# Modulated transformer block: attention beside convolution, then a gated convolutional FFN

A Trainium2 kernel in Tile, and a series of changes to it. Each change is traced through the code, then its result is given.

The kernel works through a list of weight slots: input projection, output projection, FFN up and FFN down. Each slot loads a weight piece into a `raw` tile, ScalarE and VectorE split it into an F32R `hi` and `lo` part two slots ahead, and TensorE multiplies both parts into PSUM tiles made by `bank`, of which there are eight. Between the slots, tasks registered with `at` run by slot number and class: modulation columns and gates, attention, convolution, norms and evacuations. In the `x` phase, half slots for the FFN down product stand between the up slots; `evac_sum` takes their sums out and a joining step combines them later. Tile derives the waits between engines, and slots of a tag are given out in the order of the code's first writes.

## The inputs

The reference program's inputs, by name, type and shape:

~~~text
x: float32 [1, 256, 2048]
c: float32 [1, 2048]
w_ada: float32 [1, 2048, 12288]
b_ada: float32 [1, 12288]
norm1_g: float32 [1, 2048]
w_in: float32 [1, 2048, 6144]
q_norm_g: float32 [1, 128]
k_norm_g: float32 [1, 128]
conv_w: float32 [1, 3, 1024]
conv_b: float32 [1, 1024]
attn_out_g: float32 [1, 1024]
conv_out_g: float32 [1, 1024]
w_out: float32 [1, 2048, 2048]
norm2_g: float32 [1, 2048]
w_ffn_up: float32 [1, 2048, 11264]
ffn_conv_w: float32 [1, 3, 11264]
ffn_conv_b: float32 [1, 11264]
w_ffn_down: float32 [1, 5632, 2048]
~~~

## The kernel

This version passes the check below. Parts that the changes do not touch are left out, as marked.

~~~python
from contextlib import ExitStack
import concourse.bass as bass
import concourse.tile as tile
from concourse import mybir
from concourse.masks import make_identity
from concourse._compat import with_exitstack
F32 = mybir.dt.float32
F32R = mybir.dt.float32r
AF = mybir.ActivationFunctionType
ALU = mybir.AluOpType
AX = mybir.AxisListType
P = 128
D = 2048
S = 256
NK = D // P
ATT = 1024
HD = 128
NH = 8
DFF = 5632
EPS = 1e-6
SCALE = HD ** -0.5
NEG = -1e30
SH1, SC1, G1, SH2, SC2, G2 = range(6)
CFG = {'plan': [['a', 0, 6], ['b', 0, 6],
          ['x', [6, 7, 8, 9, 10, 11, 12, 13, 14, 15, 16, 17, 18, 19, 20, 21],
           [[0, 1, 2, 3], [4, 5, 6, 7], [8, 9, 10, 11]], [[0, 'A'], [1, 'A'], [0, 'B'], [1, 'B']],
           [[0, 1, 2, 3], [0, 1, 2, 3], [1, 3], [1, 3], [1, 3], [1, 3], [0, 0, 1, 1, 2, 2, 3, 3], [1, 3], [1, 3],
            [1, 3], [1, 3], [0, 0, 1, 1, 2, 2, 3, 3], [1, 3], [1, 3], [1, 3], [1, 3]]]],
 'last': 12,
 'gate_rows': [32, 36, 38, 42, 44, 46, 54, 56, 58, 60, 62, 66, 74, 78, 82, 86],
 'unit_act': [0, 1, 2, 3, 4, 5, 6, 7],
 'join': [[-8, -6], [4, 6]],
 'ada': [[0, 2, 256, False, 0, 5], [2, 0, 2048, False, 26, 22], [5, 0, 2048, False, 40, 32],
         [0, 8, 512, True, 11, 12], [3, 8, 512, False, 55, 7], [4, 0, 1024, False, 23, 22], [0, 4, 512, True, 4, 6],
         [0, 12, 512, False, 17, 4], [1, 4, 512, False, 3, 7], [4, 12, 512, False, 67, 8], [1, 8, 1024, False, 9, 8],
         [1, 2, 256, True, 1, 2], [4, 8, 512, False, 64, 8], [3, 0, 1024, False, 46, 10]],
 'bufs': [42, 6, 6, 3, 3],
 'turns': [['c', 0, 2], ['v', 0, 2], ['g', 0, 2], ['x', 0, 2], ['q', 0, 2], ['q', 2, 4], ['c', 2, 4], ['k', 0, 4],
           ['g', 2, 4], ['x', 2, 4], ['x', 4, 8], ['v', 2, 4], ['g1', 4, 8], ['k1', 4, 8], ['v0', 4, 8], ['c', 4, 8],
           ['g0', 4, 8], ['v1', 4, 8], ['q1', 4, 8], ['q0', 4, 16], ['k0', 4, 8], ['k0', 8, 16], ['v0', 8, 16],
           ['q1', 8, 12], ['q1', 12, 16], ['k1', 8, 16], ['v1', 8, 16], ['c0', 8, 16], ['x0', 8, 16], ['g0', 8, 16],
           ['x1', 8, 16], ['c1', 8, 16], ['g1', 8, 16]],
 'fill': [[3, 12]],
 'fill_at': [0, 14, 11],
 'tr3': 0,
 'keep': {},
 'taps': [1, 0, 22],
 'sslag': 1,
 'split': 8,
 'heads': [2, 8, 8, 4, 5, 5, 4, 4],
 'head_steps': [1, 1, 2, 3, 5],
 'conv': [[1, 3, 3, 3, 5, 8, 8, 8], [1, 2, 3, 2, 2, 3, 5, 5]],
 'qk': [[3, 5], [3, 7]],
 'norms': [52, 55],
 'x1': 47,
 'fcols': 14,
 'vload': 17,
 'slag': [[1, 3], [2, 5]],
 'hold': [1, 1, 0],
 'evac': [1, 1, 1],
 'sq': [5, 8, 2],
 'tr': [4, 7, 3],
 'part': 2,
 'up': [0, 1, 3],
 'gate': [7, 8, 14, 15],
 'cls': {'add': 2,
         'h2_rest': 1,
         'att_n': 1,
         'qk_norm': 0,
         'out_norm': 0,
         'cols': -1,
         'conv_q': 0,
         'att_q': -1,
         'up_gate': 2,
         'hold_a': 2,
         'spread': 1,
         'conv_m': 0,
         'ffn_cols': 0,
         'h_chunks': 1,
         'evac_a': 2,
# ... lines 81 to 93 left out
         'att_o': 2,
         'gate_down': -1,
         'conv_g': 2,
         'conv_c': -1,
         'evac_in': 0,
         'qk_root': 0,
         'evac_out': -1,
         'bias': -1,
         'add_bias': -1,
         'up_silu': 2,
         'ss_cols': -1,
         'sum_rows': 1,
         'evac_sum': -1,
         'join_load': 1,
         'join_sum': 2},
 'up0': [[1, 2, 4], [0, 3, 4], [0, 2, 2], [1, 3, 5], [4, 5, 8], [6, 7, 9]],
 'la': 2,
 'near': 3,
 'h2_wide': 12,
 'direct': 4,
 'spill': [8, 3],
 'back': [2, 3, 8, 9],
 'x_first': [1, 2, 3, 4, 6, 8, 9, 10, 11, 12, 13, 14, 18, 20, 21, 22, 26, 27, 30, 31, 34, 37, 42, 43, 44, 45, 47, 48,
             49, 50, 51, 53, 56, 60, 61, 62, 65, 66, 67, 69, 74, 80, 82],
 'h_act': True,
 'h_lag': 0,
 'hi_late': [1, 2, 3, 9, 11, 12, 17, 18, 19, 20, 22, 23, 28, 30, 31, 39, 42, 44, 45, 47, 49, 51, 53, 54, 56, 57, 59,
             61, 65, 66, 70, 71, 72, 76, 77, 78, 79, 80, 82, 83],
 'first_hi': True,
 'cut': [4, 4, 4, 4, 4],
 'fold': 3,
 'twos': [],
 'part_lead': [4, 3, 2],
 'far': None,
 'sums_lead': 2,
 'sums_after': True}
@with_exitstack
def tile_block(
    ctx: ExitStack,
    tc: tile.TileContext,
    x, c, w_ada, b_ada, norm1_g, w_in, q_norm_g, k_norm_g, conv_w, conv_b,
    attn_out_g, conv_out_g, w_out, norm2_g, w_up, fcw, fcb, w_down, out,
):
    nc = tc.nc
    mm = nc.tensor.matmul
    act = nc.scalar.activation
    V = nc.vector
    const = ctx.enter_context(tc.tile_pool(name="const", bufs=1))
    sb = ctx.enter_context(tc.tile_pool(name="sb", bufs=1))
    ps = ctx.enter_context(tc.tile_pool(name="ps", bufs=1, space=bass.MemoryType.PSUM))
    ctx.enter_context(tc.manual_schedule())
    def bank(name):
        return ps.tile([P, 512], F32, tag="b", bufs=8, name=name)
    N_T2K, N_T1K, N_RAW, N_HL, N_T4K = CFG["bufs"]
    def t2k(name, dt=F32):
        return sb.tile([P, 512], dt, tag="t2k", bufs=N_T2K, name=name)
    def t1k(name, dt=F32):
        return sb.tile([P, 256], dt, tag="t1k", bufs=N_T1K, name=name)
    def small(n, name):
        return sb.tile([P, n], F32, tag="small", bufs=16, name=name, padded_shape=[P, 32])
    def t4k(name, dt=F32):
        return sb.tile([P, 1024], dt, tag="t4k", bufs=N_T4K, name=name)
    def rows(t, srcs, queue):
        at = 0
        for src, r in srcs:
            queue.dma_start(t[at:at + r, :], src)
            at += r
    def by_p(v):
        return v.rearrange("(r p) -> r p", p=P)
# ... lines 163 to 166 left out
    ident = const.tile([P, P], F32, name="ident")
    make_identity(nc, ident)
    ones = const.tile([P, P], F32, name="ones")
    nc.vector.memset(ones, 1.0)
    onesr = const.tile([P, P], F32R, name="onesr")
    V.tensor_copy(onesr, ones)
    mask = const.tile([P, P], F32, name="mask")
# ... lines 174 to 176 left out
    maskb, identb = (const.tile([P, P], mybir.dt.bfloat16, name=n) for n in ("maskb", "identb"))
# ... lines 178 to 180 left out
    def to_cols(v, n, name):
        p = bank("pv_" + name)
        nc.tensor.transpose(p[:, :n], v[:n, :], ident[:n, :n])
        t = const.tile([P, n], F32, name=name)
        act(t, p[:, :n], AF.Copy)
        return t
    def rsqrt_a(ss, n, scale):
        m, t = small(n, "rsm"), small(n, "rst")
        V.tensor_scalar(m, ss, scale, EPS, op0=ALU.mult, op1=ALU.add)
        act(t, m, AF.Sqrt)
        return m, t
    def rsqrt_b(r, m, t):
        V.reciprocal(out=r, in_=t)
        V.scalar_tensor_tensor(out=t, in0=r, scalar=-0.5, in1=r, op0=ALU.mult, op1=ALU.mult)
        V.tensor_tensor(out=t, in0=t, in1=m, op=ALU.mult)
        V.scalar_tensor_tensor(out=r, in0=t, scalar=1.5, in1=r, op0=ALU.add, op1=ALU.mult)
    def rsqrt(r, ss, n, scale):
        rsqrt_b(r, *rsqrt_a(ss, n, scale))
    pending, ready = [], []
    def want(issue, key=None):
        pending.append((issue, key))
    def load_next():
        if not pending:
            return
        issue, key = pending.pop(0)
# ... lines 206 to 208 left out
        t = sb.tile([P, 4, 512], F32, tag="raw", bufs=N_RAW, name="raw")
        issue(t)
        ready.append((key, t))
    def take(key):
        n = [k for k, _ in ready].index(key)
        return ready.pop(n)[1]
    def w_load(w, k0, nk, cols):
        def issue(t):
            if len(cols) == 1:
                a, n = cols[0]
                nc.sync.dma_start(
                    t[:, :nk, :n], w[0, k0 * P:(k0 + nk) * P, a:a + n].rearrange("(k p) f -> p k f", p=P))
            else:
                at = 0
                for a, n in cols:
                    nc.sync.dma_start(
                        t[:, :nk, at:at + n],
                        w[0, k0 * P:(k0 + nk) * P, a:a + n].rearrange("(k p) f -> p k f", p=P))
                    at += n
        return issue
    splits, halfway = [], []
    held = []
    def weight_sums(n):
        t = take(("w", n))
        V.tensor_tensor(out=t[:, 1::2], in0=t[:, 1:3], in1=t[:, 3:4].to_broadcast([P, 2, 512]), op=ALU.add)
        V.tensor_tensor(out=t[:, 2], in0=t[:, 1], in1=t[:, 2], op=ALU.add)
        V.tensor_tensor(out=t[:, 0], in0=t[:, 0], in1=t[:, 2], op=ALU.add)
        held.append(t)
    def split_hi(i, gate=None):
        half = slots[i][1]
        t = held.pop(0) if half == "B" else take(("w", i))
        n = {"A": 3, "B": 4}.get(half, half)
        if gate is not None:
            w = t[:, :n]
            V.tensor_tensor(out=w, in0=w, in1=gB[gate].unsqueeze(1).to_broadcast([P, n, 512]), op=ALU.mult)
        hi = sb.tile([P, 4, 512], F32R, tag="hi", bufs=N_HL, name="hi")
        act(hi[:, :n], t[:, :n], AF.Copy)
        halfway.append((t, hi, n))
    def split_lo():
        t, hi, n = halfway.pop(0)
        lo = sb.tile([P, 4, 512], F32R, tag="lo", bufs=N_HL, name="lo")
        V.tensor_tensor(out=lo[:, :n], in0=t[:, :n], in1=hi[:, :n].bitcast(F32), op=ALU.subtract)
        splits.append((hi, lo))
        load_next()
    csil = const.tile([P, NK], F32, name="csil")
    crep = const.tile([P, NK, 32], F32, name="crep")
    A1 = const.tile([P, NK], F32, name="A1")
    B1 = const.tile([P, NK], F32, name="B1")
    A2 = const.tile([P, NK], F32, name="A2")
    B2 = const.tile([P, NK], F32, name="B2")
    class Ada:
        def __init__(self, part, c0, n, pe):
            self.part, self.c0, self.n, self.pe = part, c0, n, pe
            self.rows = 2048 // n
            self.tiles = NK // self.rows
            self.nch = n // P
            self.acc = None
            self.two = []
        def want(self, r):
            a = self.part * D + self.c0 * P
            k0 = r * self.rows
            def issue(t):
                nc.sync.dma_start(self.view(t), w_ada[0, k0 * P:(k0 + self.rows) * P, a:a + self.n]
                                  .rearrange("(k p) f -> p k f", p=P))
            return issue
        def home(self):
            what = f"ada{self.part}_{self.c0}"
            self.acc = sb.tile([P, 4, 512], F32, tag="raw", bufs=N_RAW, name=what).rearrange("p a b -> p (a b)")
            nc.gpsimd.memset(self.acc, 0.0)
            a = self.part * D + self.c0 * P
            nc.gpsimd.dma_start(self.acc[0:1, :], b_ada[0:1, a:a + self.n])
        def view(self, t):
            return t.rearrange("p a b -> p (a b)").rearrange("p (k f) -> p k f", f=self.n)
        def consume(self, r):
            t = self.view(take((self, r)))
            if r == 0 and self.acc is None:
                what = f"ada{self.part}_{self.c0}"
                self.acc = (bank(what) if self.pe else t4k(what) if self.n > 512 else t2k(what))[:, :self.n]
            for j in range(self.rows):
                i = self.rows * r + j
                if self.pe:
                    q = 32 * (j % 4)
                    mm(self.acc[q:q + 32, :], crep[:, i, :], t[:, j, :],
                       start=(r == 0 and j < 4), stop=(r == self.tiles - 1 and j >= self.rows - 4),
                       tile_position=(0, q))
                elif i == 0 and self.n <= 1024:
                    V.tensor_scalar(self.acc, t[:, j, :], csil[:, i:i + 1], None, op0=ALU.mult)
                else:
                    V.scalar_tensor_tensor(out=self.acc, in0=t[:, j, :], scalar=csil[:, i:i + 1],
                                           in1=self.acc, op0=ALU.mult, op1=ALU.add)
            load_next()
        def gate(self):
            return self.part in (G1, G2)
        def evac(self):
            if self.pe:
                ev = t2k(f"adae{self.part}_{self.c0}")[:, :self.n]
                act(ev, self.acc, AF.Copy)
                self.acc = ev
        def sum_rows(self):
            p = bank(f"adab{self.part}")
            for j in range(4):
# ... lines 310 to 314 left out
            for j in range(4):
                nc.gpsimd.dma_start(gsum[self.part == G2:(self.part == G2) + 1, 512 * j:512 * j + 512],
                                    r[32 * j:32 * j + 1, :])
        def spread(self):
            i = int(self.part == G2)
            nc.gpsimd.dma_start(self.acc, gsum[i:i + 1, :].to_broadcast([P, D]))
            for f in range(4):
                gB[self.part, f] = self.acc[:, 512 * f:512 * f + 512]
        def cols(self, bare=False):
            m = self.nch
            z = small(8, "adaz")[:, :m]
# ... lines 326 to 349 left out
    gsum = nc.dram_tensor("gate_sums", (2, D), F32, kind="Internal").ap()
    gB = {}
    slots, tasks, extra = [], {}, {}
    def at(i, f, *a):
        tasks.setdefault(i, []).append((CFG["cls"].get(f.__name__, 0), f, a))
# ... lines 355 to 359 left out
    QK = ["q0", "k0", "v0", "q1", "k1", "v1"]
    CV = ["c0", "x0", "g0", "c1", "x1", "g1"]
    COL = {"q0": 0, "q1": 1, "k0": 2, "k1": 3, "v0": 4, "v1": 5, "g0": 6, "g1": 7, "c0": 8, "c1": 9,
           "x0": 10, "x1": 11}
    def halves(v):
        return v[:, :256], v[:, 256:]
    def mm_tok(key, hi, lo, kts, nk, first, last, by_t=False, halves=False):
        if first:
            mainp[key] = [bank(f"m{key}{t}") for t in range(3 if halves else 2)]
# ... lines 369 to 414 left out
    for i, (fs, k) in enumerate(turns):
        def near(f, d):
            u = uses[f]
            n = u.index(i) + d
            return 0 <= n < len(u) and abs(u[n] - i) <= CFG["keep"].get(f, CFG["near"])
        def go(hi, lo, fs=fs, k=k, new=[not near(f, -1) for f in fs], end=[not near(f, 1) for f in fs]):
            m = 4 // len(fs)
            for h, f in enumerate(fs):
                mm_tok(f, hi[:, h::len(fs)], lo[:, h::len(fs)], [hT[k + j] for j in range(m)], m, new[h], end[h])
        def go_first(hi, lo, fs=fs, end=[not near(f, 1) for f in fs]):
            for f in fs:
                mainp[f] = [bank(f"m{f}{t}") for t in range(2)]
# ... lines 427 to 440 left out
    N_IN = len(slots)
    mixT = {}
    x1, x1T = {}, {}
    ss2 = const.tile([P, 4, 2], F32, name="ss2")
    rAC = {}
    def load_x():
        for t in range(2):
            for f in range(4):
                x1[t, f] = t2k(f"x1_{t}{f}")
                nc.sync.dma_start(x1[t, f], x[0, t * P:(t + 1) * P, f * 512:(f + 1) * 512])
    def evac_a(f):
        done.add("ea")
        for t in range(2):
            y = t2k(f"y{f}{t}")
            V.scalar_tensor_tensor(out=y, in0=mainp["A", f][t], scalar=rAC["A"][:, t:t + 1], in1=gB[G1, f],
                                   op0=ALU.mult, op1=ALU.mult)
            V.tensor_tensor(out=x1[t, f], in0=y, in1=x1[t, f], op=ALU.add)
    ya = {}
    def hold_a(f):
        assert ("A", f) in done
        for t in range(2):
            ya[t, f] = t2k(f"y{f}{t}")
            act(ya[t, f], mainp["A", f][t], AF.Copy, scale=rAC["A"][:, t:t + 1])
# ... lines 464 to 472 left out
    def sq_out(f):
        assert f"ev{f}" in done
        done.add(f"sq{f}")
        for t in range(2):
            act(t2k("x1s"), x1[t, f], AF.Square, accum_out=ss2[:, f, t:t + 1])
    def rows_of(t, f):
        return out[0, t * P:(t + 1) * P, f * 512:(f + 1) * 512]
    def spill(f):
        assert f"sq{f}" in done and f"tr{f}" in done
        for t in range(2):
            nc.scalar.dma_start(rows_of(t, f), x1.pop((t, f)))
    def unspill(f):
        for t in range(2):
            x1[t, f] = t2k(f"x1_{t}{f}")
            nc.sync.dma_start(x1[t, f], rows_of(t, f))
# ... lines 488 to 498 left out
    def ss_part():
        assert {"sq0", "sq1", "sq2"} <= done
        done.add("part")
        V.tensor_reduce(out=ss2[:, 3], in_=ss2[:, :3].rearrange("p f t -> p t f"), axis=AX.X, op=ALU.add)
        V.tensor_scalar(ss2[:, 3], ss2[:, 3], 1.0 / D, EPS, op0=ALU.mult, op1=ALU.add)
        act(small(2, "pre"), ss2[:, 3], AF.Sqrt)
# ... lines 505 to 507 left out
        def go(hi, lo, part=part, f=f, k=k, tf=n == len(seq) - 1):
            mm_tok((part, f), hi, lo, [mixT[k + j] for j in range(4)], 4, k % 8 == 0, k % 8 == 4, tf, (part, f) == ("C", 3))
            if k % 8 == 4:
                done.add((part, f))
# ... lines 512 to 522 left out
    N_OUT = len(slots)
    h2T, gT, zp = {}, {}, {}
    nrm = {}
    def evac_c(f):
# ... lines 527 to 530 left out
        y = [t2k(f"z{f}{t}") for t in range(2)]
        def one(t, s, i):
            V.scalar_tensor_tensor(out=y[t][:, s], in0=g[i][:, :s.stop - s.start], scalar=r[:, t:t + 1], in1=gB[G1, f][:, s],
                                   op0=ALU.mult, op1=ALU.mult)
# ... lines 535 to 539 left out
        def root(t, i):
            V.scalar_tensor_tensor(out=m[:, t:t + 1], in0=q[:, i:i + 1], scalar=1.0 / D, in1=ss2[:, 3, t:t + 1],
                                   op0=ALU.mult, op1=ALU.add)
            act(nrm["t"][:, t:t + 1], m[:, t:t + 1], AF.Sqrt)
# ... lines 544 to 551 left out
    def diag(t):
        r = nrm["r"][:, t:t + 1]
        rsqrt_b(r, nrm["m"][:, t:t + 1], nrm["t"][:, t:t + 1])
        nrm["d", t] = t1k("n2d")[:, :P]
        V.tensor_scalar(nrm["d", t], ident, r, None, op0=ALU.mult)
# ... lines 557 to 571 left out
    def h2_rest(ks):
        h2_chunks(ks, rB[0])
# ... lines 574 to 608 left out
    def pair(t):
        return t.rearrange("p (k t) -> p k t", k=2)
# ... lines 611 to 615 left out
    for f in range(4):
        at(N_OUT + CFG["spill"][0] + f * CFG["spill"][1], spill, f)
    def conv3(b, y, w, bias, i, taps):
        for j in range(2):
            s = slice(j * 256, j * 256 + 256)
# ... lines 621 to 633 left out
    ub, uy = {}, {}
    def up_sum(grp, one):
        new = grp not in ub
        if one:
# ... lines 638 to 655 left out
        else:
            for a, b in zip(ub[grp], c):
                V.tensor_tensor(out=a, in0=a, in1=b, op=ALU.add)
        del zp[grp]
    def up_conv(grp):
        uy[grp] = [t2k(f"uy{grp}") for _ in range(2)]
        for w in range(2):
            conv3(ub[grp][w], uy[grp][w], fcols[:3], fcols[3], w * 44 + 2 * grp, CFG["taps"][1] if grp < CFG["taps"][2] else 0)
        del ub[grp]
    def up_silu(grp):
        act(uy[grp][0], uy[grp][0], AF.Silu)
# ... lines 667 to 676 left out
    def part_hi(grp, half):
        g = gS[grp] if half == "B" else gW[grp]
        rounded[grp] = t2k(f"gh{grp}", F32R)
        act(rounded[grp], g, AF.Copy)
    def part_lo(grp, half):
# ... lines 682 to 685 left out
        if half == "A":
            gA[grp] = v[0], v[3], v[2]
        elif half == "B":
            gU[grp] = v[3], v[1], v[2], v[0]
        else:
            for j in range(2):
                gT[2 * grp + j] = (hi[:, j * 256:(j + 1) * 256], lo[:, j * 256:(j + 1) * 256])
    def up_gate(grp):
        g, u = uy.pop(grp)
        V.tensor_tensor(out=g, in0=g, in1=u, op=ALU.mult)
        gW[grp] = g
    dacc = {}
    gated = {}
    def fold(f):
        return f >= CFG["fold"]
    def evac_down(f):
        assert f"gd{f}" in done
        for t in range(2):
            y = t2k(f"d{f}{t}")
            w = 256 if f == 3 and t == 1 else 512
            for h in range(0, 512, w):
# ... lines 707 to 710 left out
                else:
                    V.tensor_tensor(out=y[:, s], in0=p[:, :w], in1=gB[G2, f][:, s], op=ALU.mult)
                    V.tensor_tensor(out=y[:, s], in0=y[:, s], in1=x1[t, f][:, s], op=ALU.add)
                nc.sync.dma_start(rows_of(t, f)[:, s], y[:, s])
    def gate_down(f):
        done.add(f"gd{f}")
        for t in range(2):
            V.tensor_tensor(out=dacc[t, f], in0=dacc[t, f], in1=gB[G2, f], op=ALU.mult)
            V.tensor_tensor(out=x1[t, f], in0=dacc[t, f], in1=x1[t, f], op=ALU.add)
    scr = nc.dram_tensor("down_sums", (2, 8, P, 512), F32, kind="Internal").ap()
# ... lines 721 to 733 left out
    def join_load(cp):
        joined[cp] = [t2k("ju") if (cp, j) in summed else None for j in range(8)]
        for j, y in enumerate(joined[cp]):
            if y is not None:
                nc.sync.dma_start(y, scr[cp, j])
    def join_sum(cp):
        p2, q3, p1, q4, q7, q6, q5, x22 = joined.pop(cp)
        sub, add = ALU.subtract, ALU.add
        if p1 is not None:
            for o, x, y, f in ((q6, q6, p1, sub), (p2, p2, p1, add), (q7, q6, q7, sub), (q6, q6, q5, sub),
                               (q4, q4, q7, sub), (q7, q7, q5, sub), (q3, q3, q6, add)):
                V.tensor_tensor(out=o, in0=x, in1=y, op=f)
            if x22 is None:
                x22 = q7
            else:
# ... lines 749 to 751 left out
    STD = {(0, 0): 0, (0, 1): 1, (1, 0): 3, (1, 1): 7}
    USE = {"s": (0, 1, 3, 7), "A": (0, 1, 2), "B": (3, 4, 5, 6)}
    def down_std(seg, cp, grp, ends):
        def go(hi, lo):
            for low in (False, True):
                for k in range(2):
                    for n in range(2):
                        for t in range(2):
                            j = STD[t, n]
                            key = seg, cp, j
                            a, b = (v[:, t * P:(t + 1) * P] for v in gT[2 * grp + k])
                            if low:
                                mm(bank_of(key), a, lo[:, 2 * k + n], start=False, stop=j in ends and k == 1)
                            else:
                                mm(bank_of(key), a, hi[:, 2 * k + n], start=key not in begun, stop=False)
                                begun.add(key)
                                mm(bank_of(key), b, hi[:, 2 * k + n], start=False, stop=False)
        return go
    def down_unit(seg, cp, grp, half, ends):
        def go(hi, lo):
            st = (gU if half == "B" else gA)[grp]
            for low in (False, True):
                for n, j in enumerate(USE[half]):
                    key, (a, b) = (seg, cp, j), st[n]
                    if low:
                        mm(bank_of(key), a, lo[:, n], start=False, stop=j in ends)
                    else:
                        mm(bank_of(key), a, hi[:, n], start=key not in begun, stop=False)
                        begun.add(key)
                        mm(bank_of(key), b, hi[:, n], start=False, stop=False)
        return go
    def bank_of(key):
        seg, cp, j = key
        m = mainp.setdefault(("U", seg, cp), {})
        if j not in m:
            m[j] = bank(f"u{j}")
        return m[j]
    UNITS = {grp for ph in CFG["plan"] if ph[0] == "x" for batch in ph[2] for grp in batch}
    def pair_w(grp, cp, half=None):
        def issue(t):
            if half == "A":
                w = w_down[0, :, cp * 1024:(cp + 1) * 1024]
                nc.sync.dma_start(t[:, :2].rearrange("p a b -> p (a b)"), w[2 * grp * P:(2 * grp + 1) * P])
                nc.sync.dma_start(t[:, 2], w[(2 * grp + 1) * P:(2 * grp + 2) * P, :512])
                return
            nc.sync.dma_start(t.rearrange("p (k h) f -> p k (h f)", k=2),
                              w_down[0, 2 * grp * P:(2 * grp + 2) * P, cp * 1024:(cp + 1) * 1024]
                              .rearrange("(k p) f -> p k f", p=P))
        return issue
    cut = [CFG["split"]]
    UP_SLOTS, LATE = [], set()
    def up_slots(grp, ka, kb, one, hold, between=None):
        for k in range(ka, kb, 4):
            def go(hi, lo, k=k):
                if k == ka:
                    zp[grp] = [bank(f"z{grp}_{ft}") for ft in range(4)]
                begins, ends = k == ka, k + 4 == kb
                order = [(j, ft) for j in range(4) for ft in range(4)]
                if kb - ka == NK and (begins or ends):
                    order = [(j, ft) for ft in range(4) for j in range(4)]
                if one:
                    for j in range(4):
                        for ft in range(4):
                            o, a = zp[grp][ft][:, :256], slice(ft * P, (ft + 1) * P)
                            for w, v in ((hi, 0), (hi, 1), (lo, 0)):
                                mm(o, w[:, j, a], h2T[k + j][:, v * 256:v * 256 + 256],
                                   start=begins and j == 0 and w is hi and not v,
                                   stop=ends and j == 3 and w is lo)
                    return
                wide = [e + (1,) for e in order]
                low = [e + (0,) for e in order]
                if begins and ends:
                    run = wide[:4] + low + wide[4:]
                elif begins or between or not ends and k // 4 % 2 == 0:
                    run = wide + low
                else:
                    run = low + wide
                for j, ft, w in run:
                    late = run[-1][2] == 0
                    if w:
                        mm(zp[grp][ft], hi[:, j, ft * P:(ft + 1) * P], h2T[k + j],
                           start=begins and j == 0, stop=ends and j == 3 and not late)
                    else:
                        mm(zp[grp][ft][:, :256], lo[:, j, ft * P:(ft + 1) * P], h2T[k + j][:, :256],
                           start=False, stop=ends and j == 3 and late)
            UP_SLOTS.append(len(slots))
            slots.append((w_load(w_up, k, 4, [(grp * 256, 256), (DFF + grp * 256, 256)]), 4, go))
            if k + 4 == kb:
                at(len(slots), up_sum, grp, one)
            if between:
                between(k // 4)
        if kb == NK:
            lag = CFG["up0"][grp] if grp < len(CFG["up0"]) else [0, 1, 1] if grp == 21 else CFG["up"]
            for n, f in zip(lag, (up_conv, up_silu, up_gate)):
                at(UP_SLOTS[-1] + 1 + hold + n, f, grp)
    def half_slot(seg, cp, half, grp, end):
        n = len(slots)
        if not cp:
            ls, lh, ll = CFG["part_lead"]
            if half == "A":
                at(n - ls, part_s, grp)
            at(n - lh, part_hi, grp, half)
            at(n - ll, part_lo, grp, half)
        slots.append((pair_w(grp, cp, half), half, down_unit(seg, cp, grp, half, USE[half] if end else ())))
        if end:
            LATE.add(len(slots))
            for j in USE[half]:
                at(len(slots), evac_sum, seg, cp, j)
    for n, (what, *a) in enumerate(CFG["plan"]):
        if what == "x":
# ... lines 862 to 864 left out
            for i, grp in enumerate(ups):
                def between(k):
                    for m in range(places[i].count(k)):
                        if todo:
                            half_slot(*todo.pop(0))
                up_slots(grp, 0, NK, False, 0, between)
            assert not todo
            continue
        for grp in range(*a):
            ka, kb = {"a": (0, CFG["split"]), "b": (CFG["split"], NK), "u": (0, NK)}[what]
            up_slots(grp, ka, kb, what == "a" and grp < CFG["direct"], 0)
    for f in range(4):
        at(len(slots) + CFG["gate"][f], gate_down, f)
        at(len(slots) + CFG["back"][f], unspill, f)
    for cp in range(2):
        at(len(slots) + CFG["join"][cp][0], join_load, cp)
        at(len(slots) + CFG["join"][cp][1], join_sum, cp)
    ka, kb = 2 * CFG["last"], DFF // P
    parts = []
    for f in range(0, 4, 2):
        k = ka
        for n in CFG["cut"]:
            parts += [(f, k, n), (f + 1, k, n)]
            k += n
        assert k == kb
    LAST0 = len(slots)
    for grp in range(CFG["last"], DFF // P // 2):
        n = len(slots) + next(i for i, (f, k, m) in enumerate(parts) if k <= 2 * grp < k + m)
        ls, lh, ll = CFG["part_lead"]
        at(n - lh, part_hi, grp, "s")
        at(n - ll, part_lo, grp, "s")
    for f, k, n in parts:
        def go(hi, lo, f=f, k=k, n=n):
            last = k + n == kb
            mm_tok(("D", f), hi, lo, [gT[k + j] for j in range(n)], n, k == ka, last, last, f == 3)
        if fold(f):
            gated[len(slots)] = (G2, f)
        slots.append((w_load(w_down, k, n, [(f * 512, 512)]), n, go))
        if k + n == kb:
            at(len(slots), evac_down, f)
    ready_at = {}
    def spread_loads(g, a, span, late=0):
        for r in range(g.tiles):
            s = a + (r // 2 * 2 if (g.part, g.c0) in CFG["twos"] else r) * span // g.tiles
            if g.part == G2:
                n = CFG["gate_rows"][r]
                s = UP_SLOTS[n] if n < len(UP_SLOTS) else LAST0 + n - len(UP_SLOTS)
            extra.setdefault(s, []).append((g, r))
        at(s + 1, g.evac)
        s += late
        if g.gate():
            assert g.n == D
            for n, f in zip(CFG["slag"][g.part == G2], (g.sum_rows, g.spread)):
                at((LAST0 if g.part == G2 else s) + n, f)
        else:
            at(s + 2, g.cols)
        ready_at.update({(g.part, g.c0 + k): s + 2 for k in range(g.nch)})
    ada_init = [Ada(SC1, 0, 256, True), Ada(SH1, 0, 256, True)]
    def h_chunks(ks):
        assert all((part, k) in done for k in ks for part in (SC1, SH1))
        for k in ks[::2]:
            t, hi, lo = t2k("hf"), t2k(f"h{k}", F32R), t2k(f"hl{k}", F32R)
            for j in range(2):
                s = slice(j * 256, (j + 1) * 256)
                act(t[:, s], xnT[k // 2][:, s], AF.Identity, scale=A1[:, k + j:k + j + 1], bias=B1[:, k + j:k + j + 1])
                hT[k + j] = hi[:, s], lo[:, s]
            act(hi, t, AF.Copy)
            V.tensor_tensor(out=lo, in0=t, in1=hi.bitcast(F32), op=ALU.subtract)
    fill = []
    for part, c0 in CFG["fill"]:
        g = Ada(part, c0, 512, True)
        fill += [(g, r) for r in range(g.tiles)]
    n0, n1, n2 = CFG["fill_at"]
    extra.setdefault(N_OUT - 1, []).extend(fill[:n0])
    fill_a, fill_b = fill[n0:n0 + n1], fill[n0 + n1:n0 + n1 + n2]
    for i, (g, r) in enumerate(fill):
        if i >= n0 + n1 + n2:
            extra.setdefault(N_OUT + (i - n0 - n1 - n2) // 2, []).append((g, r))
        if r == g.tiles - 1:
# ... lines 944 to 946 left out
            ready_at.update({(g.part, g.c0 + k): a + 1 for k in range(4)})
    for part, c0, n, pe, a, span, *late in CFG["ada"]:
        spread_loads(Ada(part, c0, n, pe), a, span, *late)
    by_slot = {}
    for k in range(2, NK):
# ... lines 952 to 957 left out
    ssq = const.tile([P, 32], F32, name="ssq")
    rqk = const.tile([P, 32], F32, name="rqk")
    ssA = const.tile([P, 2], F32, name="ssA")
    def col(which, t, h):
        return (h // 4) * 16 + (0 if which == "q" else 8) + t * 4 + h % 4
    def qk_stat(f):
        which, half = f[0], int(f[1])
        done.add(f + "s")
        assert f in done
        for t in range(2):
            y = t2k("sqj")
# ... lines 969 to 972 left out
    def qk_rs(half):
        return ssq[:, 16 * half:16 * half + 16], rqk[:, 16 * half:16 * half + 16]
    rs = {}
    def qk_root(half):
        assert f"q{half}s" in done and f"k{half}s" in done
        rs[half] = rsqrt_a(qk_rs(half)[0], 16, 1.0 / HD)
    def qk_norm(half):
        rsqrt_b(qk_rs(half)[1], *rs[half])
        done.add(f"qk{half}")
        i = col("q", 0, 4 * half)
        V.tensor_scalar(rqk[:, i:i + 8], rqk[:, i:i + 8], SCALE, None, op0=ALU.mult)
        for t in range(2):
            i = col("k", t, 4 * half)
# ... lines 986 to 989 left out
    ssC = const.tile([P, 2], F32, name="ssC")
    def att_t(h):
        assert f"qk{h // 4}" in done
        p = bank(f"at{h}")
        for i, w in enumerate("qk"):
# ... lines 995 to 1001 left out
    def att_s(h):
        qT, kT = att[h]
        p = bank(f"as{h}")
        mm(p[:, :128], qT[:, :128], kT[:, :128], start=True, stop=False)
        mm(p[:, :128], identb, maskb, start=False, stop=True)
        mm(p[:, 128:384], qT[:, 128:], kT, start=True, stop=False)
        mm(p[:, 256:384], identb, maskb, start=False, stop=True)
        s = t2k("s")[:, :384]
        m, z = small(2, "m"), small(2, "z")
# ... lines 1011 to 1017 left out
    def att_n(h):
        s, z, _ = att[h]
        r = small(2, "r")
        V.reciprocal(out=r, in_=z)
        act(s[:, :128], s[:, :128], AF.Copy, scale=r[:, 0:1])
        act(s[:, 128:], s[:, 128:], AF.Copy, scale=r[:, 1:2])
        att[h] = (s,)
    def att_p(h):
        s, = att[h]
        p = bank(f"ap{h}")
        for j in range(3):
            nc.tensor.transpose(p[:, j * P:(j + 1) * P], s[:, j * P:(j + 1) * P], ident)
        pt = t2k("pt")[:, :384]
        act(pt, p[:, :384], AF.Copy)
        att[h] = pt, None, None, None
    def att_o(h):
        assert f"v{h // 4}" in done
        pt, *_, none = att[h]
        assert none is None and len(_) == 2
        p = bank(f"ao{h}")
        v = [pacc[f"v{h // 4}", t][:, (h % 4) * P:(h % 4 + 1) * P] for t in range(2)]
        mm(p[:, :256], v[0], pt[:, :256], start=True, stop=False)
        mm(p[:, 128:256], v[1], pt[:, 256:], start=False, stop=True)
        both = h // 2 in two
        if not both:
            two[h // 2] = t2k("my"), t2k("sq")
        y, q = two[h // 2]
        one = slice(h % 2 * 256, h % 2 * 256 + 256)
        act(y[:, one], p[:, :256], AF.Copy, scale=gain["A"][:, h:h + 1])
        act(q[:, one], p[:, :256], AF.Square)
        if both:
            hi, lo = t2k("mixh", F32R), t2k("mixl", F32R)
# ... lines 1050 to 1073 left out
    def att_q(h):
        assert h % 2 and h in mixT and h - 1 in mixT
        done.update((f"ss{h - 1}", f"ss{h}"))
        add_square("A", two[h // 2][1], len([1 for g in range(8) if f"ss{g}" in done]) == 2,
                   all(f"ss{g}" in done for g in range(8)))
    def out_norm(w, s):
        assert "ss" + w in done
        r = const.tile([P, 2], F32, name="r" + w)
        rsqrt(r, s, 2, 1.0 / ATT)
        rAC[w] = r
# ... lines 1084 to 1099 left out
    def conv_p(half):
        assert f"c{half}" in done and f"x{half}" in done
        done.add(f"p{half}")
        for t in range(2):
            a, b = pacc[f"c{half}", t], pacc[f"x{half}", t]
            V.tensor_tensor(out=a, in0=a, in1=b, op=ALU.mult)
    def tr_tok(f, h):
        p = bank(f"tr{f}{h}")
        for k in range(2):
            for t in range(2):
                nc.tensor.transpose(p[:, k * 256 + t * P:k * 256 + (t + 1) * P],
                                    pacc[f, t][:, (2 * h + k) * P:(2 * h + k + 1) * P], ident)
        return p
    def conv_c(half, h):
        assert f"p{half}" in done
        p, c = t2k("cp"), t2k("cv")
        act(p, tr_tok(f"c{half}", h), AF.Copy)
        i = 4 * half + 2 * h
        conv3(p, c, gain["cw"], gain["cb"], i, CFG["taps"][0])
        cv[half, h] = c
    def conv_g(half, h):
        assert f"g{half}" in done
        done.add(f"gm{half}{h}")
        V.tensor_tensor(out=cv[half, h], in0=tr_tok(f"g{half}", h), in1=cv[half, h], op=ALU.mult)
    def conv_m(half, h):
        assert f"gm{half}{h}" in done
        c = cv.pop((half, h))
        hi, lo, y = t2k("mixh", F32R), t2k("mixl", F32R), t2k("my")
# ... lines 1128 to 1135 left out
    def conv_q(half):
        done.add(f"cq{half}")
        for h in range(2):
            add_square("C", cq.pop((half, h)), half == 0 and h == 0, half == 1 and h == 1)
# ... lines 1140 to 1152 left out
    LA = CFG["la"]
    consume = []
    FAR = CFG["far"]
    def ahead(i):
        a, b = (n + LA + (FAR is not None and n > FAR) for n in (i, i + 1))
        return [n for n in range(a, b) if n < len(slots)]
    steps = [("a", g, r) for g in ada_init for r in range(g.tiles)]
# ... lines 1160 to 1174 left out
    for t in range(2):
        r = sb.tile([P, 4, 512], F32, tag="hi", bufs=N_HL, name="xr").rearrange("p a b -> p (a b)")
# ... lines 1177 to 1184 left out
    junk = sb.tile([P, 4, 512], F32, tag="lo", bufs=N_HL, name="j1").rearrange("p a b -> p (a b)")
# ... lines 1186 to 1188 left out
    def xn_tr(*js, ts=(0, 1)):
        for t in ts:
            for j in js:
                if j not in xnP:
                    xnP[j] = bank(f"xn{j}")
                for k in range(2):
# ... lines 1195 to 1204 left out
    for t in range(2):
        d = t1k("n1d")[:, :P]
        V.tensor_scalar(d, ident, r1[:, t:t + 1], None, op0=ALU.mult)
        mm(pr[:, t * P:(t + 1) * P], ones, d, start=True, stop=True)
    rT = t1k("n1rT")
    act(rT, pr[:, :256], AF.Copy)
    def xn_norm(*js):
        for j in js:
            xnT[j] = t2k(f"xnT{j}")
            V.tensor_tensor(out=xnT[j].rearrange("p (k t) -> p k t", k=2), in0=xnP.pop(j).rearrange("p (k t) -> p k t", k=2),
                            in1=rT.unsqueeze(1).to_broadcast([P, 2, 256]), op=ALU.mult)
# ... lines 1216 to 1227 left out
    hi, lo = (sb.tile([P, 4, 512], F32R, tag=g, bufs=N_HL, name=g) for g in ("hi", "lo"))
# ... lines 1229 to 1237 left out
    else:
        act(hi[:, s], w[:, s], AF.Copy)
    z, _ = ada_init[1].cols(True)
    for k, (s, h, hk) in enumerate(parts):
        act(hT[k][0], h, AF.Identity, bias=z[:, k:k + 1])
        if not k:
            act(hi[:, parts[1][0]], w[:, parts[1][0]], AF.Copy)
    for k, (s, h, hk) in enumerate(parts):
# ... lines 1246 to 1264 left out
    def ffn_cols():
        v1c = to_cols(vecs[0], 66, "v1c")
        gain.update(n2=v1c[:, 0:16], cw=[v1c[:, 16 + 8 * k:24 + 8 * k] for k in range(3)], cb=v1c[:, 40:48],
                    A=v1c[:, 48:56], C=v1c[:, 56:64], q=v1c[:, 64:65], k=v1c[:, 65:66])
        for k, v in enumerate(vecs[1:]):
            fcols.append(to_cols(v, 88, f"fc{k}"))
    at(CFG["vload"], load_v)
    at(CFG["vload"] + CFG["fcols"], ffn_cols)
    for i in range(len(slots)):
        hi_late = i == N_OUT or i in CFG["hi_late"] or i in LATE
        last = i in CFG["x_first"]
        if not hi_late and not last:
            for n in ahead(i):
                split_hi(n, gated.get(n))
        now[0] = i
        todo = sorted(tasks.pop(i, []), key=lambda e: e[0])
        for c, f, a in todo:
            if c < 2:
                f(*a)
        if not last:
            for n in ahead(i):
                if hi_late:
                    split_hi(n, gated.get(n))
                m = n + CFG["sums_lead"]
                if m < len(slots) and slots[m][1] == "B" and not CFG["sums_after"]:
                    weight_sums(m)
                split_lo()
                if m < len(slots) and slots[m][1] == "B" and CFG["sums_after"]:
                    weight_sums(m)
        for c, f, a in todo:
            if c == 2:
                f(*a)
        hi, lo = splits.pop(0)
        slots[i][2](hi, lo)
        for g, r in extra.get(i, []):
            g.consume(r)
        if last:
            for n in ahead(i):
                split_hi(n, gated.get(n))
                split_lo()
                m = n + CFG["sums_lead"]
                assert m >= len(slots) or slots[m][1] != "B"
    for i in sorted(tasks):
        for _, f, a in sorted(tasks[i], key=lambda e: e[0]):
            f(*a)
_INS = ['x', 'c', 'w_ada', 'b_ada', 'norm1_g', 'w_in', 'q_norm_g', 'k_norm_g', 'conv_w', 'conv_b',
        'attn_out_g', 'conv_out_g', 'w_out', 'norm2_g', 'w_ffn_up', 'ffn_conv_w', 'ffn_conv_b',
        'w_ffn_down']
_OUTS = [((1, 256, 2048), 'float32')]
def kernel(**inputs):
    import numpy as _np
    import concourse.bacc as _bacc
    import concourse.tile as _tile
    from concourse import mybir as _mybir
    from concourse.bass_utils import run_bass_kernel_spmd as _run
    nc = _bacc.Bacc("TRN2", target_bir_lowering=False, num_devices=1)
    arrays, args = {}, []
    for name in _INS:
        a = _np.ascontiguousarray(inputs[name])
        arrays[f"in_{name}_dram"] = a
        args.append(nc.dram_tensor(f"in_{name}_dram", a.shape, _mybir.dt.from_np(a.dtype), kind="ExternalInput").ap())
    for i, (shape, dtype) in enumerate(_OUTS):
        dt = _mybir.dt.from_np(_np.dtype(dtype))
        args.append(nc.dram_tensor(f"out_{i}_dram", shape, dt, kind="ExternalOutput").ap())
# ... lines 1329 to 1334 left out
~~~

## The check

Each version is built for the chip and then run in the instruction-level simulator with its race detector on. The run must end, and the outputs must be finite and agree with the reference within bounds. A version can fail by a data race (a PSUM bank conflict among them), a semaphore race, a deadlock, NaN or inf, wrong values, a read of memory that it has not written, or a refusal by the build. The simulator fills memory that was never written with NaN and refuses most reads of bytes that still belong to an earlier tile. Tile gives a tile its slot at its first write; tiles of one tag take their slots in the order in which the code first writes them, while other ready work may be reordered; a deadlock over slots is found when the kernel is built.

## Change 1, to the kernel above

~~~diff
--- before.py
+++ after.py
@@ -24,10 +24,10 @@
 CFG = {'plan': [['a', 0, 6], ['b', 0, 6],
           ['x', [6, 7, 8, 9, 10, 11, 12, 13, 14, 15, 16, 17, 18, 19, 20, 21],
            [[0, 1, 2, 3], [4, 5, 6, 7], [8, 9, 10, 11]], [[0, 'A'], [1, 'A'], [0, 'B'], [1, 'B']],
-           [[0, 1, 2, 3], [0, 1, 2, 3], [1, 3], [1, 3], [1, 3], [1, 3], [0, 0, 1, 1, 2, 2, 3, 3], [1, 3], [1, 3],
-            [1, 3], [1, 3], [0, 0, 1, 1, 2, 2, 3, 3], [1, 3], [1, 3], [1, 3], [1, 3]]]],
+           [[1, 2, 3], [1, 2, 3], [1, 2, 3], [1, 2, 3], [1, 2, 3], [1, 2, 3], [1, 2, 3], [1, 2, 3], [1, 2, 3],
+            [1, 2, 3], [1, 2, 3], [1, 2, 3], [1, 2, 3], [1, 2, 3], [1, 2, 3], [1, 2, 3]]]],
  'last': 12,
- 'gate_rows': [32, 36, 38, 42, 44, 46, 54, 56, 58, 60, 62, 66, 74, 78, 82, 86],
+ 'gate_rows': [24, 28, 32, 36, 40, 44, 48, 52, 56, 60, 64, 68, 72, 76, 80, 84],
  'unit_act': [0, 1, 2, 3, 4, 5, 6, 7],
  'join': [[-8, -6], [4, 6]],
  'ada': [[0, 2, 256, False, 0, 5], [2, 0, 2048, False, 26, 22], [5, 0, 2048, False, 40, 32],
@@ -44,7 +44,7 @@
  'fill_at': [0, 14, 11],
  'tr3': 0,
  'keep': {},
- 'taps': [1, 0, 22],
+ 'taps': [1, 2, 22],
  'sslag': 1,
  'split': 8,
  'heads': [2, 8, 8, 4, 5, 5, 4, 4],
@@ -55,7 +55,7 @@
  'x1': 47,
  'fcols': 14,
  'vload': 17,
- 'slag': [[1, 3], [2, 5]],
+ 'slag': [[1, 3], [8, 12]],
  'hold': [1, 1, 0],
  'evac': [1, 1, 1],
  'sq': [5, 8, 2],
@@ -106,7 +106,7 @@
          'evac_sum': -1,
          'join_load': 1,
          'join_sum': 2},
- 'up0': [[1, 2, 4], [0, 3, 4], [0, 2, 2], [1, 3, 5], [4, 5, 8], [6, 7, 9]],
+ 'up0': [[1, 2, 4], [0, 3, 4], [0, 2, 2], [0, 1, 3], [2, 2, 4], [2, 4, 6]],
  'la': 2,
  'near': 3,
  'h2_wide': 12,
@@ -124,9 +124,7 @@
  'fold': 3,
  'twos': [],
  'part_lead': [4, 3, 2],
- 'far': None,
- 'sums_lead': 2,
- 'sums_after': True}
+ 'far': None}
 @with_exitstack
 def tile_block(
     ctx: ExitStack,
@@ -800,7 +798,7 @@
         return issue
     cut = [CFG["split"]]
     UP_SLOTS, LATE = [], set()
-    def up_slots(grp, ka, kb, one, hold, between=None):
+    def up_slots(grp, ka, kb, one, hold, between=lambda n: None):
         for k in range(ka, kb, 4):
             def go(hi, lo, k=k):
                 if k == ka:
@@ -822,24 +820,22 @@
                 low = [e + (0,) for e in order]
                 if begins and ends:
                     run = wide[:4] + low + wide[4:]
-                elif begins or between or not ends and k // 4 % 2 == 0:
+                elif begins or not ends and k // 4 % 2 == 0:
                     run = wide + low
                 else:
                     run = low + wide
                 for j, ft, w in run:
-                    late = run[-1][2] == 0
                     if w:
                         mm(zp[grp][ft], hi[:, j, ft * P:(ft + 1) * P], h2T[k + j],
-                           start=begins and j == 0, stop=ends and j == 3 and not late)
+                           start=begins and j == 0, stop=ends and j == 3)
                     else:
                         mm(zp[grp][ft][:, :256], lo[:, j, ft * P:(ft + 1) * P], h2T[k + j][:, :256],
-                           start=False, stop=ends and j == 3 and late)
+                           start=False, stop=False)
             UP_SLOTS.append(len(slots))
             slots.append((w_load(w_up, k, 4, [(grp * 256, 256), (DFF + grp * 256, 256)]), 4, go))
             if k + 4 == kb:
                 at(len(slots), up_sum, grp, one)
-            if between:
-                between(k // 4)
+            between(k // 4)
         if kb == NK:
             lag = CFG["up0"][grp] if grp < len(CFG["up0"]) else [0, 1, 1] if grp == 21 else CFG["up"]
             for n, f in zip(lag, (up_conv, up_silu, up_gate)):
@@ -907,15 +903,14 @@
         for r in range(g.tiles):
             s = a + (r // 2 * 2 if (g.part, g.c0) in CFG["twos"] else r) * span // g.tiles
             if g.part == G2:
-                n = CFG["gate_rows"][r]
-                s = UP_SLOTS[n] if n < len(UP_SLOTS) else LAST0 + n - len(UP_SLOTS)
+                s = UP_SLOTS[CFG["gate_rows"][r]]
             extra.setdefault(s, []).append((g, r))
         at(s + 1, g.evac)
         s += late
         if g.gate():
             assert g.n == D
-            for n, f in zip(CFG["slag"][g.part == G2], (g.sum_rows, g.spread)):
-                at((LAST0 if g.part == G2 else s) + n, f)
+            at(s + CFG["slag"][g.part == G2][0], g.sum_rows)
+            at(s + CFG["slag"][g.part == G2][1], g.spread)
         else:
             at(s + 2, g.cols)
         ready_at.update({(g.part, g.c0 + k): s + 2 for k in range(g.nch)})
@@ -1285,12 +1280,9 @@
             for n in ahead(i):
                 if hi_late:
                     split_hi(n, gated.get(n))
-                m = n + CFG["sums_lead"]
-                if m < len(slots) and slots[m][1] == "B" and not CFG["sums_after"]:
-                    weight_sums(m)
                 split_lo()
-                if m < len(slots) and slots[m][1] == "B" and CFG["sums_after"]:
-                    weight_sums(m)
+                if n + 1 < len(slots) and slots[n + 1][1] == "B":
+                    weight_sums(n + 1)
         for c, f, a in todo:
             if c == 2:
                 f(*a)
@@ -1302,8 +1294,7 @@
             for n in ahead(i):
                 split_hi(n, gated.get(n))
                 split_lo()
-                m = n + CFG["sums_lead"]
-                assert m >= len(slots) or slots[m][1] != "B"
+                assert n + 1 >= len(slots) or slots[n + 1][1] != "B"
     for i in sorted(tasks):
         for _, f, a in sorted(tasks[i], key=lambda e: e[0]):
             f(*a)
~~~

The change respaces the unit half slots, retimes the second gate's rows, `sum_rows`, `spread` and the early up tasks, changes `taps`, runs `weight_sums` one slot ahead, and simplifies the matmul order and stop flags in `up_slots`. Two things are to be checked: whether `zp`, the unit sums and `sum_rows` never need more than eight `bank` tiles at once, and whether `weight_sums` fills `held` before `split_hi` pops it.

A pass over four groups opens `USE["A"]`, three banks, or `USE["B"]`, four. `evac_sum` stands one slot after the pass's last half slot, in class -1, ahead of that slot's matmuls. `zp[grp]` takes four more, and `up_sum` reads them one slot after the group's last k slot, before the next group opens its own. That is 4 + 4 = 8. The last gate row is `UP_SLOTS[84]`, group 21's first slot s. With `[1, 2, 3]` the group fills s to s+6 and `LAST0` is s+7: `up_sum` at s+6, `evac_sum` at s+7, `sum_rows` at s+8. Only the two banks of `("D", 0)` are open by then, so `sum_rows` finds one free.

With `'la': 2`, slot i splits n = i+2 and then calls `weight_sums(n + 1)`. A B slot m is appended to `held` in slot m-3 and popped by `split_hi` in slot m-2, in order and one at a time. The other branch serves `x_first`, which ends at 82. With 48 input, 16 output and 24 early up slots, the first B slot is 108, so its assertion holds.

Verdict: it passes the check.

Result: the version passed the check.

## Change 2, to the kernel above

~~~diff
--- before.py
+++ after.py
@@ -24,10 +24,10 @@
 CFG = {'plan': [['a', 0, 6], ['b', 0, 6],
           ['x', [6, 7, 8, 9, 10, 11, 12, 13, 14, 15, 16, 17, 18, 19, 20, 21],
            [[0, 1, 2, 3], [4, 5, 6, 7], [8, 9, 10, 11]], [[0, 'A'], [1, 'A'], [0, 'B'], [1, 'B']],
-           [[0, 1, 2, 3], [0, 1, 2, 3], [1, 3], [1, 3], [1, 3], [1, 3], [0, 0, 1, 1, 2, 2, 3, 3], [1, 3], [1, 3],
-            [1, 3], [1, 3], [0, 0, 1, 1, 2, 2, 3, 3], [1, 3], [1, 3], [1, 3], [1, 3]]]],
+           [[0, 0, 1, 1, 2, 2, 3, 3], [1, 3], [1, 3], [1, 3], [1, 3], [0, 0, 1, 1, 2, 2, 3, 3], [1, 3], [1, 3],
+            [1, 3], [1, 3], [0, 0, 1, 1, 2, 2, 3, 3], [1, 3], [1, 3], [1, 3], [1, 3], []]]],
  'last': 12,
- 'gate_rows': [32, 36, 38, 42, 44, 46, 54, 56, 58, 60, 62, 66, 74, 78, 82, 86],
+ 'gate_rows': [25, 26, 27, 28, 30, 31, 32, 34, 36, 45, 46, 47, 48, 66, 67, 68],
  'unit_act': [0, 1, 2, 3, 4, 5, 6, 7],
  'join': [[-8, -6], [4, 6]],
  'ada': [[0, 2, 256, False, 0, 5], [2, 0, 2048, False, 26, 22], [5, 0, 2048, False, 40, 32],
@@ -55,7 +55,7 @@
  'x1': 47,
  'fcols': 14,
  'vload': 17,
- 'slag': [[1, 3], [2, 5]],
+ 'slag': [[1, 3], [8, 12]],
  'hold': [1, 1, 0],
  'evac': [1, 1, 1],
  'sq': [5, 8, 2],
@@ -106,7 +106,7 @@
          'evac_sum': -1,
          'join_load': 1,
          'join_sum': 2},
- 'up0': [[1, 2, 4], [0, 3, 4], [0, 2, 2], [1, 3, 5], [4, 5, 8], [6, 7, 9]],
+ 'up0': [[1, 2, 4], [0, 3, 4], [0, 2, 2], [0, 1, 3], [2, 2, 4], [2, 4, 6]],
  'la': 2,
  'near': 3,
  'h2_wide': 12,
@@ -907,15 +907,14 @@
         for r in range(g.tiles):
             s = a + (r // 2 * 2 if (g.part, g.c0) in CFG["twos"] else r) * span // g.tiles
             if g.part == G2:
-                n = CFG["gate_rows"][r]
-                s = UP_SLOTS[n] if n < len(UP_SLOTS) else LAST0 + n - len(UP_SLOTS)
+                s = UP_SLOTS[CFG["gate_rows"][r]]
             extra.setdefault(s, []).append((g, r))
         at(s + 1, g.evac)
         s += late
         if g.gate():
             assert g.n == D
-            for n, f in zip(CFG["slag"][g.part == G2], (g.sum_rows, g.spread)):
-                at((LAST0 if g.part == G2 else s) + n, f)
+            at(s + CFG["slag"][g.part == G2][0], g.sum_rows)
+            at(s + CFG["slag"][g.part == G2][1], g.spread)
         else:
             at(s + 2, g.cols)
         ready_at.update({(g.part, g.c0 + k): s + 2 for k in range(g.nch)})
~~~

The change starts the unit half slots in larger groups from up group 6, moves the second gate's rows into earlier up slots, times `sum_rows` and `spread` from the last row, and shortens three `up0` lags. Two things are to be checked: whether `gW[grp]` is written before `part_s` and `part_hi` need it, and whether a `bank` slot can come free for `sum_rows` beside `zp` and the unit sums.

Let X be group 6's first slot. Groups 0 to 3 close at X-11, X-9, X-7 and X-5, and `up_gate` adds 1 and the last `up0` number: X-6, X-4, X-4, X-1. Their A half slots stand at X+1, X+2, X+4 and X+5, so `part_s`, four slots ahead, runs at X-3, X-2, X and X+1, with `part_hi` one later. Each `gW[grp]` comes first.

The last gate row is `UP_SLOTS[68]`, group 17's first slot s, so `sum_rows` runs at s+8, in class 1, before that slot's matmuls. Forty half slots lie before group 17. A B pass therefore opens four banks at s+2 and needs half slots s+5, s+8 and s+11. Group 18 opens `zp` at s+6, four banks, and needs k slots s+9 and s+10. All eight are held.

`sum_rows` asks for a ninth, for a sum over partitions into PSUM, which is a matmul. Under `tc.manual_schedule()` it precedes the matmuls of s+8 to s+11, and the Trainium skill's TensorE page has matmuls start in program order. The bank waits for matmuls queued behind its own user.

Verdict: it deadlocks.

Result: the version deadlocked.

~~~text
DeadlockException: Deadlock detected!
Tile adab5_8633 (needed by I-8634, InstMatmult from kernel.py::311) is waiting for a slot of tag 'b' of pool 'ps' (bufs=8); all of that tag's slots are held by u3_8399, u4_8402, u5_8405, u6_8408, z18_0_8552, z18_1_8553, z18_2_8554, z18_3_8555.
Tile raw_8668 (needed by I-8669, InstDMACopy from kernel.py::224) is waiting for a slot of tag 'raw' (without tag= or offset=, a tile's tag is its name) of pool 'sb' (bufs=6); all of that tag's slots are held by ada5_0_5100, raw_8460, raw_8513, raw_8548, raw_8592, raw_8646.
If the tiles on a line above must be live at the same time, raise bufs= for their tag or give some of them another tag.
  line 1328, in kernel: with _tile.TileContext(nc) as tc:
~~~

## Change 3, on top of change 1

~~~diff
--- before.py
+++ after.py
@@ -55,14 +55,14 @@
  'x1': 47,
  'fcols': 14,
  'vload': 17,
- 'slag': [[1, 3], [8, 12]],
+ 'slag': [[1, 3], [4, 9]],
  'hold': [1, 1, 0],
  'evac': [1, 1, 1],
  'sq': [5, 8, 2],
  'tr': [4, 7, 3],
  'part': 2,
  'up': [0, 1, 3],
- 'gate': [7, 8, 14, 15],
+ 'gate': [4, 5, 12, 13],
  'cls': {'add': 2,
          'h2_rest': 1,
          'att_n': 1,
@@ -112,7 +112,7 @@
  'h2_wide': 12,
  'direct': 4,
  'spill': [8, 3],
- 'back': [2, 3, 8, 9],
+ 'back': [1, 2, 9, 10],
  'x_first': [1, 2, 3, 4, 6, 8, 9, 10, 11, 12, 13, 14, 18, 20, 21, 22, 26, 27, 30, 31, 34, 37, 42, 43, 44, 45, 47, 48,
              49, 50, 51, 53, 56, 60, 61, 62, 65, 66, 67, 69, 74, 80, 82],
  'h_act': True,
~~~

The change issues the second gate's `sum_rows` and `spread` four and three slots earlier, moves `gate_down` earlier, and shifts the `unspill` calls by one slot. Two things are to be checked: whether a `bank` slot can come free for `sum_rows` at its new place beside `zp` and the unit sums, and whether `dacc`, `x1` and `gB[G2, f]` are all written before `gate_down` reads them.

The last gate row is `UP_SLOTS[84]`, group 21's first slot s. With three half slots per group, group 21 has k slots at s, s+1, s+3 and s+5 and half slots at s+2, s+4 and s+6. The last four of the 48 half slots form a B pass, at s-1, s+2, s+4 and s+6; it opens four banks at s-1 and gives them up in `evac_sum` at s+7. `zp[21]` opens four at s and is read by `up_sum` at s+6, after the k slot s+5.

`sum_rows` now runs at s+4, in class 1, before that slot's matmuls, and asks for a ninth bank for its partition sum, a matmul. The eight holders need the matmuls of s+4, s+5 and s+6. Under `tc.manual_schedule()` TensorE keeps the code's order, in which those follow it. Each side waits for the other.

The second place is in order: with `LAST0` at s+7, `spread` stands at +2, `join_sum` at -6 and +6, `unspill` at +1, +2, +9 and +10, and `gate_down` at +4, +5, +12 and +13.

Verdict: it deadlocks.

Result: the version deadlocked.

~~~text
DeadlockException: Deadlock detected!
Tile adab5_9523 (needed by I-9524, InstMatmult from kernel.py::309) is waiting for a slot of tag 'b' of pool 'ps' (bufs=8); all of that tag's slots are held by u3_9347, u4_9350, u5_9353, u6_9356, z21_0_9370, z21_1_9371, z21_2_9372, z21_3_9373.
Tile raw_9558 (needed by I-9559, InstDMACopy from kernel.py::217) is waiting for a slot of tag 'raw' (without tag= or offset=, a tile's tag is its name) of pool 'sb' (bufs=6); all of that tag's slots are held by ada5_0_4948, raw_9407, raw_9413, raw_9461, raw_9480, raw_9536.
If the tiles on a line above must be live at the same time, raise bufs= for their tag or give some of them another tag.
  line 1320, in kernel: with _tile.TileContext(nc) as tc:
~~~

## Change 4, on top of change 1

~~~diff
--- before.py
+++ after.py
@@ -106,13 +106,13 @@
          'evac_sum': -1,
          'join_load': 1,
          'join_sum': 2},
- 'up0': [[1, 2, 4], [0, 3, 4], [0, 2, 2], [0, 1, 3], [2, 2, 4], [2, 4, 6]],
+ 'up0': [[1, 2, 4], [0, 3, 4], [0, 2, 2], [1, 3, 5], [4, 5, 8], [6, 7, 9]],
  'la': 2,
  'near': 3,
  'h2_wide': 12,
  'direct': 4,
  'spill': [8, 3],
- 'back': [2, 3, 8, 9],
+ 'back': [1, 2, 9, 10],
  'x_first': [1, 2, 3, 4, 6, 8, 9, 10, 11, 12, 13, 14, 18, 20, 21, 22, 26, 27, 30, 31, 34, 37, 42, 43, 44, 45, 47, 48,
              49, 50, 51, 53, 56, 60, 61, 62, 65, 66, 67, 69, 74, 80, 82],
  'h_act': True,
~~~

The change lengthens the `up_conv`, `up_silu` and `up_gate` lags of groups 3 to 5 and moves `unspill` one slot earlier for two column blocks and later for the other two. Two things are to be checked: whether the `t2k` tiles live around the moved tasks fit its 42 slots without a circular wait, and whether `up_gate` sets `gW[grp]` before `part_s` and `part_hi` use it.

Let X be group 6's first slot. Groups 3, 4 and 5 close at X-5, X-3 and X-1, so `up_conv` stands at X-3, X+2 and X+6 and `up_gate` at X+1, X+6 and X+9. The fullest of their slots is X+6, where group 6 has its `up_conv` too. Counted generously: 16 tiles for `h2T`; `gW`, `gS`, hi and lo for groups 0 to 2, 12; three for group 3, whose `part_hi` runs there; the `uy` pair of group 4, 2; `ub` and `uy` pairs of groups 5 and 6, 8. That is 41 of 42, and `spill` has already given up `x1`. At `LAST0` +1 and +2, where `unspill` takes two tiles each, `h2T` is past its last read at -2, which frees 12. The other two blocks arrive at +9 and +10, live for less time, and still precede `gate_down` at +14 and +15.

`part_s` runs four slots before an A half slot. For group 3 that half slot is X+9, so `gW[3]`, set at X+1, is wanted at X+5. `gW[4]` and `gW[5]`, set at X+6 and X+9, are wanted from X+35 and X+37.

Verdict: it passes the check.

Result: the version passed the check.

## Change 5, on top of change 1

~~~diff
--- before.py
+++ after.py
@@ -55,7 +55,7 @@
  'x1': 47,
  'fcols': 14,
  'vload': 17,
- 'slag': [[1, 3], [8, 12]],
+ 'slag': [[1, 3], [2, 5]],
  'hold': [1, 1, 0],
  'evac': [1, 1, 1],
  'sq': [5, 8, 2],
@@ -106,7 +106,7 @@
          'evac_sum': -1,
          'join_load': 1,
          'join_sum': 2},
- 'up0': [[1, 2, 4], [0, 3, 4], [0, 2, 2], [0, 1, 3], [2, 2, 4], [2, 4, 6]],
+ 'up0': [[1, 2, 4], [0, 3, 4], [0, 2, 2], [1, 3, 5], [4, 5, 8], [6, 7, 9]],
  'la': 2,
  'near': 3,
  'h2_wide': 12,
~~~

The change issues the second gate's `sum_rows` and `spread` two and five slots after its last row instead of eight and twelve, and lengthens the `up0` lags of groups 3 to 5. Two things are to be checked: whether `up_gate` sets `gW[grp]` before `part_s` and `part_hi` use it, and whether a `bank` slot can come free for `sum_rows` beside `zp` and the unit sums.

Let X be group 6's first slot. Groups 3, 4 and 5 close at X-5, X-3 and X-1, and the lags 5, 8 and 9 put `up_gate` at X+1, X+6 and X+9. `part_s` runs four slots before the group's A half slot, at X+5, X+35 and X+37, and `part_hi` one later. Every `gW[grp]` is set in time.

The last gate row is `UP_SLOTS[84]`, group 21's first slot s. The final B pass has its half slots at s-1, s+2, s+4 and s+6: it took four banks at s-1 and keeps them until `evac_sum` at s+7. `zp[21]` took the other four at s, and `up_sum` reads them at s+6, after k slots s+1, s+3 and s+5.

`sum_rows` now stands at s+2, in class 1, ahead of that slot's matmuls, and its partition sum needs a ninth bank. No bank is given up without the matmuls of s+2 to s+6. They come later in the code than the matmul of `sum_rows`, and `tc.manual_schedule()` keeps TensorE's matmuls in the code's order. The wait closes on itself.

Verdict: it deadlocks.

Result: the version deadlocked.

~~~text
DeadlockException: Deadlock detected!
Tile adab5_9459 (needed by I-9460, InstMatmult from kernel.py::309) is waiting for a slot of tag 'b' of pool 'ps' (bufs=8); all of that tag's slots are held by u3_9347, u4_9350, u5_9353, u6_9356, z21_0_9370, z21_1_9371, z21_2_9372, z21_3_9373.
Tile raw_9491 (needed by I-9492, InstDMACopy from kernel.py::217) is waiting for a slot of tag 'raw' (without tag= or offset=, a tile's tag is its name) of pool 'sb' (bufs=6); all of that tag's slots are held by ada5_0_4948, raw_9319, raw_9367, raw_9407, raw_9413, raw_9472.
If the tiles on a line above must be live at the same time, raise bufs= for their tag or give some of them another tag.
  line 1320, in kernel: with _tile.TileContext(nc) as tc:
~~~
